# A change to a kernel

A Trainium2 kernel in Tile for eight cores. Each change is traced through the code before it is run; then its result is given, and at the end why.

## The inputs

From the reference program:

~~~python
D_MODEL = 1024
BATCH = 1
SEQ = 256
DEPTH = 1
DEC_BATCH = 1
DEC_SEQ = 1024
PAST_LEN = 256
GRID_W = 64
NA_HEADS = 8
NA_HEAD_DIM = D_MODEL // 16
NA_WIDTH = NA_HEADS * NA_HEAD_DIM
NA_KH = 8
NA_KW = 16
POOL_WINDOWS = (2, 4, 8, 16)
POOL_GROUPS = 4
POOL_WIDTH = D_MODEL // 4
POOL_GROUP_DIM = POOL_WIDTH // POOL_GROUPS
CONV_WIDTH = D_MODEL // 4
CONV_K = 31
N_BRANCH = 3
N_IN = 3 * NA_WIDTH + POOL_WIDTH + 2 * CONV_WIDTH + N_BRANCH * D_MODEL
FFN_HIDDEN = ((8 * D_MODEL + 3 * 256 - 1) // (3 * 256)) * 256
N_MOD = 6
EPS = 1e-6
NEG_INF = -1e30
kernel_name = "hybrid_na_pool_conv_prefix_dit_step"
_drawn_inputs = setup_float32
def setup_float32(seed: int = 0) -> dict:
    key = jax.random.key(0)
    ks = jax.random.split(key, 32)
    def nrm(k, shape, scale):
        return scale * jax.random.normal(k, shape, jnp.float32)
    D = D_MODEL
    kv_shape = (DEC_BATCH, DEPTH, PAST_LEN, NA_HEADS, NA_HEAD_DIM)
    return {
        "x_prompt": nrm(ks[0], (BATCH, SEQ, D), 1.0),
        "x_sample": nrm(ks[1], (DEC_BATCH, DEC_SEQ, D), 1.0),
        "cache_k": nrm(ks[2], kv_shape, 1.0),
        "cache_v": nrm(ks[3], kv_shape, 1.0),
        "c": nrm(ks[4], (DEC_BATCH, D), 1.0),
        "c_ctx": nrm(ks[5], (D,), 1.0),
        "w_mod": nrm(ks[6], (DEPTH, D, N_MOD * D), 0.5 * D ** -0.5),
        "b_mod": nrm(ks[7], (DEPTH, N_MOD * D), 0.02),
        "norm1_g": 1.0 + nrm(ks[8], (DEPTH, D), 0.05),
        "norm2_g": 1.0 + nrm(ks[9], (DEPTH, D), 0.05),
        "w_in": nrm(ks[10], (DEPTH, D, N_IN), D ** -0.5),
        "b_gate": nrm(ks[11], (DEPTH, N_BRANCH * D), 0.02),
        "rpb": nrm(ks[12], (DEPTH, NA_HEADS, 2 * NA_KH - 1, 2 * NA_KW - 1), 0.1),
        "w_oa": nrm(ks[13], (DEPTH, NA_WIDTH, D), NA_WIDTH ** -0.5),
        "w_pool": nrm(ks[14], (DEPTH, POOL_GROUPS, POOL_GROUP_DIM, POOL_GROUP_DIM), POOL_GROUP_DIM ** -0.5),
        "pool_scale": 1.0 + nrm(ks[15], (DEPTH, POOL_WIDTH), 0.05),
        "w_ob": nrm(ks[16], (DEPTH, POOL_WIDTH, D), POOL_WIDTH ** -0.5),
        "w_dw": nrm(ks[17], (DEPTH, CONV_K, CONV_WIDTH), CONV_K ** -0.5),
        "b_dw": nrm(ks[18], (DEPTH, CONV_WIDTH), 0.02),
        "conv_norm_g": 1.0 + nrm(ks[19], (DEPTH, CONV_WIDTH), 0.05),
        "conv_norm_b": nrm(ks[20], (DEPTH, CONV_WIDTH), 0.02),
        "w_oc": nrm(ks[21], (DEPTH, CONV_WIDTH, D), CONV_WIDTH ** -0.5),
        "w_out": nrm(ks[22], (DEPTH, D, D), D ** -0.5),
        "w_gu": nrm(ks[23], (DEPTH, D, 2 * FFN_HIDDEN), D ** -0.5),
        "w_down": nrm(ks[24], (DEPTH, FFN_HIDDEN, D), FFN_HIDDEN ** -0.5),
        "final_g": 1.0 + nrm(ks[25], (D,), 0.05),
    }
def setup_float32(seed=0):
    import zlib
    import numpy as np
    out = dict(_drawn_inputs(seed))
    spreads = {}
    factors = {'cache_k': 6.071,
     'cache_v': 5.044,
     'norm2_g': 3.706,
     'b_gate': 8.0,
     'rpb': 64.0,
     'pool_scale': 7.856,
     'b_dw': 8.0,
     'conv_norm_g': 8.0,
     'conv_norm_b': 33.991}
    for name, (base, spread) in spreads.items():
        noise = np.random.default_rng([zlib.crc32(name.encode()), seed]).standard_normal(out[name].shape)
        drawn = base * np.exp(spread * noise) if base else spread * noise
        out[name] = __import__('jax').numpy.asarray(drawn.astype(out[name].dtype))
    for name, factor in factors.items():
        out[name] = (out[name] * factor).astype(out[name].dtype)
    return out
def setup_inputs():
    return {k: jnp.asarray(v).astype(jnp.bfloat16) for k, v in setup_float32(0).items()}
~~~

## The kernel

This version passes the check below. Parts that the changes do not touch are left out, as marked.

~~~python
import numpy as np
from concourse import bass, mybir
from concourse.masks import make_identity
from concourse.replica_groups import (
    PhysicalAddress,
    get_dma_mask_from_physical,
    logical_to_physical_core_id,
)
from concourse.kernels.custom_comms.mesh import tile_mesh_allgather_device
BF = mybir.dt.bfloat16
F32 = mybir.dt.float32
ALU = mybir.AluOpType
AF = mybir.ActivationFunctionType
AX = mybir.AxisListType
GROUPS = [list(range(8))]
NEG = -1e30
NW = 21
def input_shard_spec():
    eight = ("core_a", "core_b", "hbm")
    return {
        "cache_k": (None, None, None, eight, None),
        "cache_v": (None, None, None, eight, None),
        "rpb": (None, eight, None, None),
    }
# ... lines 25 to 43 left out
def kernel(tc, ins, outs):
    nc = tc.nc
    V, S, G, T = nc.vector, nc.scalar, nc.gpsimd, nc.tensor
# ... lines 47 to 51 left out
    rpad_d = nc.dram_tensor("rpad_d", [15, 128], BF)
# ... lines 53 to 56 left out
    PE = mybir.EngineType.PE
    sync_dep = mybir.DependencyInfo(mybir.DependencyClass.Sync, mybir.DependencyReason.DATA)
    with tc.tile_pool(name="c", bufs=1) as cp, \
         tc.tile_pool(name="w", bufs=NW) as wpool, \
         tc.tile_pool(name="t", bufs=2) as tp, \
         tc.tile_pool(name="ps", bufs=1, space=bass.MemoryType.PSUM) as pp, \
         tc.manual_schedule(engines={PE, mybir.EngineType.Activation, mybir.EngineType.DVE, mybir.EngineType.SP}):
        def mm():
            return pp.tile([128, 512], F32, name="mm", tag="mm", bufs=3)
        def mmb():
            return pp.tile([128, 1024], BF, name="mmb", tag="mm", bufs=3)
        def mm2():
            return pp.tile([128, 1024], F32, name="sp", tag="sp", bufs=2)
        issued = []
        def wload(src, shape, after=None):
            t = wpool.tile(shape, BF, name="wt", tag="w")
            d = nc.sync.dma_start(out=t[:], in_=src)
            if len(issued) >= 3:
                tc.add_manual_dep(d.ins, issued[-3].ins.name, sync_dep, reason="queue depth")
            if after is not None:
                tc.add_manual_dep(d.ins, after.ins.name, sync_dep, reason="exchange first")
            issued.append(d)
            return t
        def win_tile(c0, after=None):
            return wload(w_in[:, c0:c0 + 256].rearrange("(k p) n -> p k n", p=128), [128, 8, 256], after)
        def all_to_all(out, src, name):
            with tc.collective(replica_groups=GROUPS, shared_outs=[out], sems=1, stream=name) as cc:
                inc = cc.remote_dma_broadcast_einops(out, src, remote_sem=cc.sems[0], rearrange="R P S F -> S P R F")
                cc.wait_inc(cc.sems[0], inc, acquire=[out])
                return cc.last_trigger
        cT = cp.tile([128, 2, 8], BF, name="cT")
        S.dma_start(out=cT[:, 0, :], in_=ins["c"][0].rearrange("(p j) -> p j", j=8))
        S.dma_start(out=cT[:, 1, :], in_=ins["c_ctx"][:].rearrange("(p j) -> p j", j=8))
        early = cp.tile([128, 8192], BF, name="early", tag="gat2")
# ... lines 91 to 96 left out
        xc32 = cp.tile([32, 1024], BF, name="xc32")
# ... lines 98 to 102 left out
        idb = cp.tile([128, 128], BF, name="idb")
        make_identity(nc, idb[:])
        mhalf = cp.tile([128, 1], F32, name="mhalf")
        V.memset(mhalf[:], -0.5)
        epsc = cp.tile([128, 1], F32, name="epsc")
        V.memset(epsc[:], 1e-6)
        warm = cp.tile([1, 1], F32, name="warm")
        S.activation(warm[:], epsc[0:1, :], AF.Tanh)
        o256 = cp.tile([128, 128], BF, name="o256")
        V.memset(o256[:], 1.0 / 256)
        o1024 = cp.tile([128, 128], BF, name="o1024")
        V.memset(o1024[:], 1.0 / 1024)
        onef = cp.tile([128, 128], F32, name="onef")
        V.memset(onef[:], 1.0)
        wbd = cp.tile([128, 2, 128], BF, name="wbd")
        V.memset(wbd[:], 0.0)
        rp = cp.tile([15, 128], BF, name="rp")
        V.memset(rp[:], 0.0)
        bb = cp.tile([128, 16, 64], BF, name="bb", tag="bb")
        V.memset(bb[:], 0.0)
        cth = cp.tile([128, 2, 8], F32, name="cth")
        S.activation(cth[:], cT[:], AF.Tanh, scale=0.5)
        vra = cp.tile([56, 128], BF, name="vra")
        S.dma_start(out=vra[0:8, :], in_=ins["norm1_g"][0].rearrange("(a p) -> a p", p=128))
        S.dma_start(out=vra[8:56, :], in_=ins["b_mod"][0].rearrange("(a p) -> a p", p=128))
        sT = cp.tile([128, 2, 8], BF, name="sT")
        V.scalar_tensor_tensor(sT[:], cth[:], 1.0, cT[:], op0=ALU.add, op1=ALU.mult)
        def heat(n):
            w_ = pp.tile([128, 8, 128], BF, name="heat", tag="pt")
            for i in range(n):
                T.transpose(w_[:, i % 8, :], idb[:], idb[:])
        recv = cp.tile([128, 8, 480], BF, name="recv", tag="recv")
        V.memset(recv[64:128, :, :], 0.0)
        heat(32)
        def norm1a(src, n, nm):
            ss = cp.tile([n, 1], F32, name="ss" + nm)
            S.activation(junk[0:n, :], src, AF.Square, accum_out=ss[:])
            return ss
        def norm1(src, dst, n, nm, ss=None):
            ss = norm1a(src, n, nm) if ss is None else ss
            V.tensor_scalar(ss[:], ss[:], 1.0 / 1024, 1e-6, op0=ALU.mult, op1=ALU.add)
            r = cp.tile([n, 1], F32, name="rs" + nm)
            pw_ = G.tensor_tensor(r[:], ss[:], mhalf[0:n, :], op=ALU.pow)
            V.tensor_scalar_mul(dst, src, r[:, 0:1])
            return pw_
        def modcols(wts, nb, name):
            ps = mm()
            for b in range(nb):
                for j in range(8):
                    T.matmul(ps[:, 2 * b:2 * b + 2], wts[b // 2][:, j, 128 * (b % 2):128 * (b % 2) + 128], sT[:, :, j],
                             start=(j == 0), stop=(j == 7))
            m = cp.tile([128, 2 * nb], F32, name=name)
            ev = V.tensor_scalar_mul(m[:], ps[:, 0:2 * nb], 0.5)
            al = cp.tile([128, 8, 2 * nb], F32, name=name + "a")
            tile_mesh_allgather_device(tc, al[:], m[:], "R p f -> S p R f", replica_groups=GROUPS, stream=name)
            return al[:].rearrange("p r (b q) -> p (r b) q", q=2), ev
        def two(v):
            return v.unsqueeze(2).to_broadcast((128, v.shape[1], 2))
# ... lines 161 to 164 left out
        vr = cp.tile([110, 128], BF, name="vr")
        row = 0
        vdmas = []
        for nm in ("norm2_g", "b_gate", "b_dw", "conv_norm_g", "conv_norm_b", "pool_scale"):
# ... lines 169 to 171 left out
        vdmas.append(G.dma_start(out=vr[40:102, :], in_=ins["w_dw"][0].rearrange("k (c p) -> (k c) p", p=128)))
        vdmas.append(G.dma_start(out=vr[102:110, :], in_=ins["final_g"][:].rearrange("(a p) -> a p", p=128)))
        for d in vdmas:
            tc.add_manual_dep(d.ins, pwc.ins.name, sync_dep, reason="later")
# ... lines 176 to 178 left out
        vta = cp.tile([128, 56], F32, name="vta")
        V.tensor_copy(vta[:], pva[:, 0:56])
        bmt = vta[:, 8:56]
        B1 = cp.tile([128, 8], F32, name="B1")
        V.scalar_tensor_tensor(B1[:], bmt[:, 8:16], 1.0, vta[:, 0:8], op0=ALU.add, op1=ALU.mult)
        wq.append(win_tile(256 * 1, ev1))
        hm = cp.tile([128, 2], F32, name="hm")
# ... lines 186 to 188 left out
        kcr = cp.tile([128, 2, 64], BF, name="kcr")
# ... lines 190 to 192 left out
        neg = cp.tile([128, 192], F32, name="neg")
        nc.sync.dma_start(out=neg[:], in_=neg_d[:, :])
        wq.append(win_tile(256 * 4))
        vc = cp.tile([128, 2, 64], BF, name="vc")
# ... lines 197 to 204 left out
        for k0 in (0, 4):
            ph = mmb()
            phs.append(ph)
            for k in range(k0, k0 + 4):
                T.transpose(ph[:, (k - k0) * 128:(k - k0) * 128 + 128], xn[:, 128 * k:128 * k + 128], idb[:])
        phc = mmb()
        for k in range(8):
            T.transpose(phc[:, 32 * k:32 * k + 32], xnc[:, 128 * k:128 * k + 128], idb[0:32, 0:32])
        heat(22)
        s1 = cp.tile([128, 8, 2], F32, name="s1")
        A1 = cp.tile([128, 8, 2], F32, name="A1")
        V.tensor_tensor(A1[:], a1[:, 8:16, :], two(vta[:, 0:8]), op=ALU.mult)
        V.tensor_tensor(A1[:], A1[:], two(B1[:]), op=ALU.add)
        V.tensor_tensor(s1[:], a1[:, 0:8, :], two(bmt[:, 0:8]), op=ALU.add)
        for k in range(4):
            a, b = (k, k + 4)
            o = 128 * k
            V.tensor_scalar(hT[:, a, 32:160], phs[0][:, o:o + 128], A1[:, a, 0:1], s1[:, a, 0:1], op0=ALU.mult, op1=ALU.add)
            S.activation(hT[:, b, 32:160], phs[1][:, o:o + 128], AF.Identity, scale=A1[:, b, 0:1], bias=s1[:, b, 0:1])
        hc = cp.tile([128, 8, 32], F32, name="hc", tag="th")
        V.tensor_tensor(hc[:], phc[:, 0:256].rearrange("p (k n) -> p k n", k=8), A1[:, :, 1:2].to_broadcast((128, 8, 32)), op=ALU.mult)
        V.tensor_tensor(hT[:, :, 160:192], hc[:], s1[:, :, 1:2].to_broadcast((128, 8, 32)), op=ALU.add)
        send = cp.tile([64, 8, 480], BF, name="send", tag="send")
        def qkv(t):
            ps = mm()
            pv2 = ps[:, 0:320].rearrange("p (b n) -> p b n", b=2)
            for b in range(2):
# ... lines 232 to 235 left out
            for h in range(2):
                dst = send[:, h0 + h:h0 + h + 3:2, o:o + 160]
                s_ = pv2[64 * h:64 * h + 64, :, :]
                ev = S.mul(dst, s_, 0.125) if t < 2 else S.copy(dst, s_)
            return ev
        norm1(xh, xnh, 64, "h", ssh)
# ... lines 242 to 247 left out
        for i, c in enumerate((0, 16, 192, 208)):
            q = 1 - i % 2
            dst = hT[:, :, c:c + 16]
            V.tensor_tensor(dst, phv[:, :, 16 * i:16 * i + 16], A1[:, :, q:q + 1].to_broadcast((128, 8, 16)), op=ALU.mult)
            V.tensor_tensor(dst, dst, s1[:, :, q:q + 1].to_broadcast((128, 8, 16)), op=ALU.add)
        V.tensor_scalar_mul(hT[:, :, 0:32], hT[:, :, 0:32], hm[:, 0:1])
        V.tensor_scalar_mul(hT[:, :, 192:224], hT[:, :, 192:224], hm[:, 1:2])
# ... lines 255 to 258 left out
        vt = cp.tile([128, 110], F32, name="vt")
        V.tensor_copy(vt[:], pv[:, 0:110])
        V.tensor_scalar_mul(vt[:, 8:32], vt[:, 8:32], 0.5)
        V.tensor_scalar_mul(vt[:, 34:38], vt[:, 34:38], 0.5)
        V.tensor_scalar_mul(vt[:, 40:102], vt[:, 40:102], 0.5)
        arena = cp.tile([128, 8192], BF, name="arena", tag="gat1")
        dg = arena[:, 0:3968].rearrange("p (k n) -> p k n", k=31)
        gt = arena[:, 4096:7936].rearrange("p (k n) -> p k n", k=24)
        for k0 in range(0, 31, 8):
            n = min(8, 31 - k0)
            G.tensor_tensor(dg[:, k0:k0 + n, :], idb[:].unsqueeze(1).to_broadcast((128, n, 128)),
                            vt[:, 41 + 2 * k0:40 + 2 * (k0 + n):2].unsqueeze(2).to_broadcast((128, n, 128)), op=ALU.mult)
        kcT = cp.tile([128, 256], BF, name="kcT")
        V.memset(kcT[64:128, :], 0.0)
# ... lines 273 to 278 left out
        all_to_all(recv[0:64, :, :], send[:], "qkv")
        gorder = [4, 5, 6, 7, 8, 9, 10, 11, 0, 1, 2, 3]
        wg = {gorder[0]: win_tile(2304 + 256 * gorder[0], sent)}
        wc[0] = win_tile(1536)
        wg[gorder[1]] = win_tile(2304 + 256 * gorder[1])
        for g in range(4):
            h = g % 2
            nc.sync.dma_start(out=wbd[64 * h:64 * h + 64, g // 2, 64 * h:64 * h + 64], in_=ins["w_pool"][0, g])
        rc = cp.tile([128, 2, 160], F32, name="rc")
        nc.sync.dma_start(out=rc[:], in_=rc_d[bass.ds(pid, 1), :, :, :].rearrange("o p c t -> (o p) c t"))
        wg.update({t: win_tile(2304 + 256 * t) for t in gorder[2:8]})
        wob = wload(ins["w_ob"][0].rearrange("(k p) n -> p k n", p=128), [128, 2, 1024])
        woc = wload(ins["w_oc"][0].rearrange("(k p) n -> p k n", p=128), [128, 2, 1024])
        for t in gorder[8:]:
            wg[t] = win_tile(2304 + 256 * t)
        wm2 = wload(wmod[:, bass.ds(pid * 512 + 2048, 256)].rearrange("(p j) n -> p j n", j=8), [128, 8, 256])
        wm3 = wload(wmod[:, bass.ds(pid * 512 + 2304, 256)].rearrange("(p j) n -> p j n", j=8), [128, 8, 256])
        woa = [wload(ins["w_oa"][0][256 * i:256 * i + 256, :].rearrange("(k p) n -> p k n", p=128), [128, 2, 1024]) for i in range(2)]
        wo = [wload(ins["w_out"][0][:, 256 * t:256 * t + 256].rearrange("(k p) n -> p k n", p=128), [128, 8, 256]) for t in range(4)]
        flip = cp.tile([128, 128], BF, name="flip")
        V.tensor_copy(flip[:], neg[:, 64:192])
        V.tensor_tensor(bb[:], bb[:], neg[:, 0:64].unsqueeze(1).to_broadcast((128, 16, 64)), op=ALU.add)
        bbi = cp.tile([128, 10, 64], BF, name="bbi")
        V.tensor_copy(bbi[:, 0:9, :], bb[:, 3:12, :])
# ... lines 303 to 305 left out
        def proj224(w):
            ps = mm()
            o = ps[:, 0:448].rearrange("p (b n) -> p b n", b=2)
            for b in range(2):
                for k in range(8):
                    T.matmul(o[:, b, :], w[:, k, 128 * b:128 * b + 128], hT[:, k, :], start=(k == 0), stop=(k == 7))
            return o
# ... lines 313 to 315 left out
        th = cp.tile([128, 2, 224], F32, name="th", tag="th")
        S.activation(th[:], cg, AF.Tanh, scale=0.5)
        hw = cp.tile([128, 2, 224], BF, name="hw")
        for (a, o, n) in segs:
            V.scalar_tensor_tensor(hw[:, :, o:o + n], th[:, :, a:a + n], 1.0, ca[:, :, a:a + n], op0=ALU.add, op1=ALU.mult)
        kvo = cp.tile([32, 1024], BF, name="kvo", tag="kvo")
        def new_kv():
            pkv = mmb()
            for kind in range(2):
                for h in range(8):
                    o = 512 * kind + 64 * h
                    c = 160 * (kind + 1) + 128
                    T.transpose(pkv[0:32, o:o + 64], send[:, h, c:c + 32], idb[0:64, 0:64])
            S.copy(kvo[:], pkv[0:32, :])
        xT = cp.tile([128, 8, 160], BF, name="xT", tag="xT")
        def residual():
            for k0 in (0, 4):
                ph = mmb()
                for k in range(k0, k0 + 4):
                    o = (k - k0) * 160
                    cs = slice(128 * k, 128 * k + 128)
                    T.transpose(ph[:, o:o + 128], xl[:, cs], idb[:])
                    T.transpose(ph[:, o + 128:o + 160], xc32[:, cs], idb[0:32, 0:32])
                S.copy(xT[:, k0:k0 + 4, :].rearrange("p k n -> p (k n)"), ph[:, 0:640])
        def gate(t):
            ps = mm()
            for b in range(2):
                for k in range(8):
                    T.matmul(ps[:, 160 * b:160 * b + 160], wg[t][:, k, 128 * b:128 * b + 128], hT[:, k, 32:192], start=(k == 0), stop=(k == 7))
            for b in range(2):
                i = 2 * t + b
                S.activation(gt[:, i, :], ps[:, 160 * b:160 * b + 160], AF.Tanh, scale=0.5, bias=vt[:, 8 + i:9 + i])
        def pool_mix():
            s2 = cp.tile([128, 2, 224], F32, name="s2")
            G.tensor_tensor(s2[:, :, 0:223], pw[:, :, 0:223], pw[:, :, 1:224], op=ALU.add)
            s4 = cp.tile([128, 2, 224], F32, name="s4")
            G.tensor_tensor(s4[:, :, 0:221], s2[:, :, 0:221], s2[:, :, 2:223], op=ALU.add)
            s8 = cp.tile([128, 224], F32, name="s8")
            G.tensor_tensor(s8[:, 0:217], s4[:, 1, 0:217], s4[:, 1, 4:221], op=ALU.add)
            s16 = cp.tile([128, 224], F32, name="s16")
            G.tensor_tensor(s16[:, 0:209], s8[:, 0:209], s8[:, 8:217], op=ALU.add)
            po_ = cp.tile([128, 2, 160], F32, name="po_")
            for (o, n, c) in ((16, 128, 0), (176, 32, 128)):
                for g, w in enumerate((2, 4, 8, 16)):
                    ph = slice(64 * (g % 2), 64 * (g % 2) + 64)
                    i = o - w // 2
                    s_ = (s2[ph, 0, i:i + n], s4[ph, 0, i:i + n], s8[ph, i:i + n], s16[ph, i:i + n])[g]
                    G.tensor_tensor(po_[ph, g // 2, c:c + n], s_, rc[ph, g // 2, c:c + n], op=ALU.mult)
            pl = cp.tile([128, 2, 160], BF, name="pl")
            for (o, n, c) in ((16, 128, 0), (176, 32, 128)):
                G.tensor_tensor(pl[:, :, c:c + n], po_[:, :, c:c + n], pw[:, :, o:o + n], op=ALU.subtract)
            return pl
        acc = cp.tile([128, 2, 192], F32, name="acc")
        acc2 = cp.tile([128, 192], F32, name="acc2")
        def conv0(ks):
            for k in ks:
                a = acc2[:] if k % 2 else acc[:, 0, :]
                w = vt[:, 40 + 2 * k:41 + 2 * k]
                if k == 0:
                    V.tensor_scalar(a, hw[:, 0, 1:193], w, vt[:, 32:33], op0=ALU.mult, op1=ALU.add)
                elif k == 1:
                    V.tensor_scalar(a, hw[:, 0, 2:194], w, None, op0=ALU.mult)
                else:
                    V.scalar_tensor_tensor(a, hw[:, 0, k + 1:k + 193], w, a, op0=ALU.mult, op1=ALU.add)
                if k == 30:
                    V.tensor_tensor(acc[:, 0, :], acc[:, 0, :], acc2[:], op=ALU.add)
        def conv1():
            ps = mm()
            for k in range(31):
                T.matmul(ps[:, 0:192], dg[:, k, :], hw[:, 1, k + 1:k + 193], start=(k == 0), stop=(k == 30))
            S.activation(acc[:, 1, :], ps[:, 0:192], AF.Identity, bias=vt[:, 33:34])
        vtok = cp.tile([128, 10, 64], BF, name="vtok")
        vcx = cp.tile([128, 3, 256], BF, name="vcx")
        for i in range(3):
            V.tensor_copy(vcx[:, i, :].rearrange("p (r n) -> p r n", r=8), recv[:, :, 160 * i + 128:160 * i + 160])
        pvv = mmb()
        for r in range(8):
            T.transpose(pvv[:, 64 * r:64 * r + 64], recv[0:64, r, 320:448], idb[0:64, 0:64])
# ... lines 394 to 396 left out
        osend = cp.tile([128, 8, 64], BF, name="osend")
        csend = cp.tile([32, 8, 64], BF, name="csend")
        def scores(r):
            sp = mm2()
            if r < 8:
                edge = r in (0, 1, 6, 7)
                j0 = (0, 0, 0, 1, 2, 3, 4, 4)[r]
                nl = 512 if edge else 640
                q = recv[:, r, 0:128]
                bias = bb[:, 2 * j0 - 2 * r + 7:2 * j0 - 2 * r + 15, :] if edge else bbi[:, 0:8, :]
                T.matmul(sp[:, nl:nl + 256], q, kcT[:], start=True, stop=True)
                T.matmul(sp[:, 0:512], q, recv[:, j0:j0 + 4, 160:288], start=True, stop=False)
                if not edge:
                    T.matmul(sp[:, 512:640], q, recv[:, j0 + 4, 160:288], start=True, stop=False)
                    T.matmul(sp[:, 512:640], flip[:], bbi[:, 8:10, :].rearrange("p a b -> p (a b)"), start=False, stop=True)
                T.matmul(sp[:, 0:512], flip[:], bias.rearrange("p a b -> p (a b)"), start=False, stop=True)
                n = nl + 256
                kb = [(128 * i, vtok[:, j0 + i, :]) for i in range(nl // 128)]
                kb += [(nl + 128 * i, vc[:, i, :]) for i in range(2)]
            else:
                a = r - 8
                n = 256
                T.matmul(sp[:, 0:256], vcx[:, 0, 128 * a:128 * a + 128], vcx[:, 1, :], start=True, stop=True)
                kb = [(128 * i, vtok[:, 8 + i, :]) for i in range(2)]
            mx = tp.tile([128, 1], F32, name="mx")
            V.tensor_reduce(mx[:], sp[:, 0:n], axis=AX.X, op=ALU.max, negate=True)
            p = tp.tile([128, 896], BF, name="p")
            sm = tp.tile([128, 1], F32, name="sm", bufs=3)
            S.activation(p[:, 0:n], sp[:, 0:n], AF.Exp, bias=mx[:], accum_out=sm[:])
            return r, p, sm, kb
        def turn(st):
            r, p, sm, kb = st
            pt = pp.tile([128, 8, 128], BF, name="pt", tag="pt")
            for i, (c, _) in enumerate(kb):
                T.transpose(pt[:, i, :], p[:, c:c + 128], idb[:])
            pts = tp.tile([128, 7, 128], BF, name="pts")
            nk = len(kb)
            S.copy(pts[:, 0:nk, :], pt[:, 0:nk, :])
            return r, pts, sm, kb
        def weigh(st):
            r, pts, sm, kb = st
            po = mm()
            for i, (c, v) in enumerate(kb):
                T.matmul(po[:, 0:64], pts[:, i, :], v, start=(i == 0), stop=(i == len(kb) - 1))
            ri = tp.tile([128, 1], F32, name="ri", bufs=3)
            V.reciprocal(ri[:], sm[:])
            if r < 8:
                return V.tensor_scalar_mul(osend[:, r, :], po[:, 0:64], ri[:])
            else:
                for i in range(4):
                    ps_ = slice(32 * i, 32 * i + 32)
                    V.tensor_scalar_mul(csend[:, 4 * (r - 8) + i, :], po[ps_, 0:64], ri[ps_, :])
        zb = cp.tile([128, 2, 160], BF, name="zb")
        def pool_out():
            ps = mm()
            for b in range(2):
                T.matmul(ps[:, 160 * b:160 * b + 160], wbd[:, b, :], pl[:, b, :], start=True, stop=True)
            for b in range(2):
                S.mul(zb[:, b, :], ps[:, 160 * b:160 * b + 160], vt[:, 38 + b:39 + b])
        hb = cp.tile([128, 2, 160], BF, name="hb")
        xc = cp.tile([128, 2, 160], F32, name="xc")
        xq = cp.tile([128, 2, 160], BF, name="xq")
        def conv_cast():
            S.copy(hb[:, :, 0:128], acc[:, :, 0:128])
            S.copy(hb[:, :, 128:160], acc[:, :, 160:192])
        def conv_mean():
            pmean = mm()
            for b in range(2):
                T.matmul(pmean[:, 0:160], o256[:], hb[:, b, :], start=(b == 0), stop=(b == 1))
            for (a, c, n) in ((0, 0, 128), (160, 128, 32)):
                V.tensor_tensor(xc[:, :, c:c + n], acc[:, :, a:a + n], pmean[:, c:c + n].unsqueeze(1).to_broadcast((128, 2, n)), op=ALU.subtract)
            S.activation(xq[:], xc[:], AF.Square)
        dl = cp.tile([128, 128], F32, name="dl")
        dc = cp.tile([32, 32], F32, name="dc")
        def conv_var():
            pvar = mm()
            for (q, c, n) in ((0, 0, 128), (1, 128, 32)):
                for b in range(2):
                    T.matmul(pvar[0:n, q:q + 1], xq[:, b, c:c + n], o256[:, 0:1], start=(b == 0), stop=(b == 1))
            for (q, n, d) in ((0, 128, dl), (1, 32, dc)):
                v = cp.tile([n, 1], F32, name=f"cv{q}")
                V.tensor_scalar(v[:], pvar[0:n, q:q + 1], 1e-6, None, op0=ALU.add)
                r = cp.tile([n, 1], F32, name=f"cr{q}")
                G.tensor_tensor(r[:], v[:], mhalf[0:n, :], op=ALU.pow)
                V.tensor_scalar_mul(d[:], idb[0:n, 0:n], r[:])
        sc = cp.tile([128, 2, 160], BF, name="sc")
        def conv_out():
            prv = mm()
            T.matmul(prv[:, 0:128], onef[:], dl[:], start=True, stop=True)
            T.matmul(prv[:, 128:160], onef[0:32, :], dc[:], start=True, stop=True)
            yn = cp.tile([128, 2, 160], F32, name="yn")
            tn = cp.tile([128, 2, 160], F32, name="tn")
            V.tensor_tensor(xc[:], xc[:], prv[:, 0:160].unsqueeze(1).to_broadcast((128, 2, 160)), op=ALU.mult)
            for b in range(2):
                V.tensor_scalar(yn[:, b, :], xc[:, b, :], vt[:, 34 + b:35 + b], vt[:, 36 + b:37 + b], op0=ALU.mult, op1=ALU.add)
            S.activation(tn[:], yn[:], AF.Tanh)
            V.scalar_tensor_tensor(sc[:], tn[:], 1.0, yn[:], op0=ALU.add, op1=ALU.mult)
        tbc = cp.tile([128, 8, 160], BF, name="tbc", tag="tbc")
        def pair(ps):
            return ps[:, 0:320].rearrange("p (m n) -> p m n", m=2)
        def side(b, m0):
            w, y = ((wob, zb), (woc, sc))[b]
            ps = mm()
            for m in (m0, m0 + 1):
                for k in range(2):
                    T.matmul(pair(ps)[:, m - m0, :], w[:, k, 128 * m:128 * m + 128], y[:, k, :], start=(k == 0), stop=(k == 1))
            g_ = gt[:, 8 + 8 * b + m0:10 + 8 * b + m0, :]
            if b == 0:
                V.scalar_tensor_tensor(tbc[:, m0:m0 + 2, :], g_, 1.0, pair(ps), op0=ALU.add, op1=ALU.mult)
            else:
                t3 = tp.tile([128, 2, 160], BF, name="t3", bufs=2)
                V.scalar_tensor_tensor(t3[:], g_, 1.0, pair(ps), op0=ALU.add, op1=ALU.mult)
                V.tensor_tensor(tbc[:, m0:m0 + 2, :], tbc[:, m0:m0 + 2, :], t3[:], op=ALU.add)
        hg1 = cp.tile([128, 8, 2], F32, name="hg1")
        s2_ = cp.tile([128, 8, 2], F32, name="s2_")
        A2 = cp.tile([128, 8, 2], F32, name="A2")
        g2 = cp.tile([128, 8, 2], F32, name="g2")
        def mod2(a2):
            V.tensor_tensor(hg1[:], a2[:, 0:8, :], two(bmt[:, 16:24]), op=ALU.add)
            V.tensor_tensor(s2_[:], a2[:, 8:16, :], two(bmt[:, 24:32]), op=ALU.add)
            V.tensor_tensor(A2[:], a2[:, 16:24, :], two(bmt[:, 32:40]), op=ALU.add)
            V.tensor_tensor(g2[:], a2[:, 24:32, :], two(bmt[:, 40:48]), op=ALU.add)
            V.tensor_scalar_mul(hg1[:], hg1[:], 0.5)
            V.scalar_tensor_tensor(A2[:], A2[:], 1.0, two(vt[:, 0:8]), op0=ALU.add, op1=ALU.mult)
        yrec = cp.tile([128, 8, 64], BF, name="yrec")
        crec = cp.tile([32, 8, 64], BF, name="crec")
        order = [8, 9, 0, 1, 2, 3, 4, 5, 6, 7]
        st = scores(order[0])
        prev = None
        for i, r in enumerate(order):
            nxt = scores(order[i + 1]) if i < 9 else None
            conv0(range(5 * i, min(31, 5 * i + 5)))
            if i == 0:
                conv1()
            if i == 8:
                conv_mean()
                a2, _ = modcols([wm2, wm3], 4, "m2")
            if i == 6:
                pool_out()
            if 1 <= i <= 8:
                gate(gorder[i - 1])
            if i == 1:
                pw = cp.tile([128, 2, 224], F32, name="pw")
                pin = proj224(wc[0])
                for (a, o, n) in segs:
                    S.copy(pw[:, :, o:o + n], pin[:, :, a:a + n])
                pl = pool_mix()
            if i == 9:
                side(0, 0)
                conv_var()
            if prev is not None:
                weigh(prev)
            if i == 2:
                all_to_all(crec[:], csend[:], "oc")
            prev = turn(st)
            st = nxt
            if i == 7:
                conv_cast()
            if i == 8:
                gate(gorder[8])
        side(0, 2)
        side(0, 4)
        sent = weigh(prev)
        all_to_all(yrec[:], osend[:], "o")
        conv_out()
        side(0, 6)
        gate(gorder[9])
        for m0 in range(0, 8, 2):
            side(1, m0)
        gate(gorder[10])
        mod2(a2)
        gate(gorder[11])
        residual()
        new_kv()
        chunks = ((0, 0, 64), (0, 64, 64), (1, 128, 32))
        dl2 = cp.tile([1, 1], F32, name="dl2")
        S.activation(dl2[:], gt[0:1, 7, 0:1], AF.Square)
        S.activation(dl2[:], dl2[:], AF.Sqrt)
        yT = cp.tile([128, 4, 160], BF, name="yT")
        def turn_ctx():
            py = mmb()
            for k in range(4):
                T.transpose(py[:, 32 * k:32 * k + 32], crec[:, 2 * k:2 * k + 2, :].rearrange("p h d -> p (h d)"), idb[0:32, 0:32])
            S.copy(yT[:, :, 128:160], py[:, 0:128].rearrange("p (k n) -> p k n", k=4))
        def turn_lat():
            for k0 in (0, 2):
                py = mmb()
                for k in (k0, k0 + 1):
                    T.transpose(py[:, 128 * (k - k0):128 * (k - k0) + 128], yrec[:, 2 * k:2 * k + 2, :].rearrange("p h d -> p (h d)"), idb[:])
                src = py[:, 0:256].rearrange("p (k n) -> p k n", k=2)
                if k0:
                    S.copy(yT[:, k0:k0 + 2, 0:128], src)
                else:
                    V.tensor_copy(yT[:, k0:k0 + 2, 0:128], src)
        mg = cp.tile([128, 8, 160], BF, name="mg", tag="mg")
        def merge(ci):
            q, c, n = chunks[ci]
            ps = mm()
            pv_ = ps[:, 0:8 * n].rearrange("p (m n) -> p m n", m=8)
            for m in range(8):
                for k in range(4):
                    T.matmul(pv_[:, m, :], woa[k // 2][:, k % 2, 128 * m:128 * m + 128], yT[:, k, c:c + n], start=(k == 0), stop=(k == 3))
            ta = tp.tile([128, 8, 64], BF, name="ta", bufs=2)
            V.scalar_tensor_tensor(ta[:, :, 0:n], gt[:, 0:8, c:c + n], 1.0, pv_, op0=ALU.add, op1=ALU.mult)
            V.tensor_tensor(mg[:, :, c:c + n], ta[:, :, 0:n], tbc[:, :, c:c + n], op=ALU.add)
        xm = cp.tile([128, 8, 160], F32, name="xm")
        sx = cp.tile([128, 2048], BF, name="sx", tag="send")
        xsq = sx[:, 0:1280].rearrange("p (m n) -> p m n", m=8)
        zrow = sx[0:1, 1280:1792]
        V.memset(zrow, 0.0)
        h2 = cp.tile([128, 8, 160], BF, name="h2")
        def wout(ci, h):
            q, c, n = chunks[ci]
            ps = mm()
            for m in range(4 * h, 4 * h + 4):
                for k in range(8):
                    T.matmul(ps[:, n * (m % 4):n * (m % 4) + n], wo[m // 2][:, k, 128 * (m % 2):128 * (m % 2) + 128], mg[:, k, c:c + n], start=(k == 0), stop=(k == 7))
            for m in range(4 * h, 4 * h + 4):
                V.scalar_tensor_tensor(xm[:, m, c:c + n], ps[:, n * (m % 4):n * (m % 4) + n], hg1[:, m, q:q + 1], xT[:, m, c:c + n], op0=ALU.mult, op1=ALU.add)
            S.activation(xsq[:, 4 * h:4 * h + 4, c:c + n], xm[:, 4 * h:4 * h + 4, c:c + n], AF.Square)
        def rstd(ci, nm):
            q, c, n = chunks[ci]
            pss = mm() if nm == "n2" else pp.tile([128, 512], F32, name="pss", tag="pt")
            for m in range(8):
                T.matmul(pss[0:n, 0:1], xsq[:, m, c:c + n], o1024[:, 0:1], start=(m == 0), stop=(m == 7))
            v = cp.tile([n, 1], F32, name=f"{nm}v{ci}")
            S.activation(v[:], pss[0:n, 0:1], AF.Sqrt, bias=epsc[0:n, :])
            r = cp.tile([n, 1], F32, name=f"{nm}r{ci}")
            V.reciprocal(r[:], v[:])
            return r
        def sumsq(ci):
            q, c, n = chunks[ci]
            pss = mm()
            for m in range(8):
                T.matmul(pss[:, 0:n], o1024[:], xsq[:, m, c:c + n], start=(m == 0), stop=(m == 7))
            r = cp.tile([128, n], F32, name=f"n2r{ci}")
            S.activation(r[:], pss[:, 0:n], AF.Sqrt, bias=epsc[:])
            V.reciprocal(r[:], r[:])
            return r
        def norm2(ci, d):
            q, c, n = chunks[ci]
            for h in range(2):
                ms = slice(4 * h, 4 * h + 4)
                xr = tp.tile([128, 4, 64], F32, name="xr", bufs=2)
                V.tensor_tensor(xr[:, :, 0:n], xm[:, ms, c:c + n], d[:].unsqueeze(1).to_broadcast((128, 4, n)), op=ALU.mult)
                for m in range(4 * h, 4 * h + 4):
                    if m % 2:
                        V.tensor_scalar(h2[:, m, c:c + n], xr[:, m % 4, 0:n], A2[:, m, q:q + 1], s2_[:, m, q:q + 1], op0=ALU.mult, op1=ALU.add)
                    else:
                        S.activation(h2[:, m, c:c + n], xr[:, m % 4, 0:n], AF.Identity, scale=A2[:, m, q:q + 1], bias=s2_[:, m, q:q + 1])
        turn_ctx()
        merge(2)
        turn_lat()
        wout(2, 0)
        merge(0)
        wout(2, 1)
        merge(1)
        d2 = sumsq(2)
        wout(0, 0)
        wout(0, 1)
        norm2(2, d2)
        wout(1, 0)
        d0 = sumsq(0)
        wout(1, 1)
        gu = cp.tile([128, 22, 160], BF, name="gu", tag="recv")
        wgu = ins["w_gu"][0]
        def ffn_mm(pab, ws, c, n):
            for (w, o) in ws:
                for b in range(2):
                    for k in range(8):
                        T.matmul(pab[:, o + 160 * b + c:o + 160 * b + c + n], w[:, k, 128 * b:128 * b + 128], h2[:, k, c:c + n], start=(k == 0), stop=(k == 7))
        def glu(t, pab):
            sl = tp.tile([128, 320], F32, name="sl")
            S.activation(sl[:], pab[:, 0:320], AF.Silu)
            V.tensor_tensor(gu[:, 2 * t:2 * t + 2, :].rearrange("p b n -> p (b n)"), sl[:], pab[:, 512:832], op=ALU.mult)
        ND = 3
        wd = []
        accs = []
        def open_acc():
            for _ in chunks:
                ps = mm()
                T.matmul(ps[:], zrow[:, 0:128], zrow, start=True, stop=False)
                accs.append(ps)
        def down(t, ci):
            q, c, n = chunks[ci]
            pv_ = accs[ci][:, 0:8 * n].rearrange("p (m n) -> p m n", m=8)
            for m in range(8):
                for k in range(2):
                    T.matmul(pv_[:, m, :], wd[t][:, k, 128 * m:128 * m + 128], gu[:, 2 * t + k, c:c + n],
                             start=False, stop=(t == 10 and m == 7 and k == 1))
        for t in range(11):
            wa = wload(wgu[:, 256 * t:256 * t + 256].rearrange("(k p) n -> p k n", p=128), [128, 8, 256], sent if t == 0 else None)
            wb = wload(wgu[:, 2816 + 256 * t:2816 + 256 * t + 256].rearrange("(k p) n -> p k n", p=128), [128, 8, 256])
            wd.append(wload(ins["w_down"][0][256 * t:256 * t + 256, :].rearrange("(k p) n -> p k n", p=128), [128, 2, 1024]))
            if t == 0:
                first = (wa, wb)
                continue
            pab = mm2()
            ws = ((wa, 0), (wb, 512))
            if t == 1:
                pab0 = mm2()
                ws0 = ((first[0], 0), (first[1], 512))
                ffn_mm(pab0, ws0, 128, 32)
                norm2(0, d0)
# ... lines 701 to 708 left out
                ffn_mm(pab, ws, 64, 64)
            else:
                ffn_mm(pab, ws, 0, 160)
            glu(t, pab)
            if t == 1:
                open_acc()
            if t - 1 < ND:
                for ci in range(3):
                    down(t - 1, ci)
        S.activation(dl2[:], gu[0:1, 21, 159:160], AF.Square)
        S.activation(dl2[:], dl2[:], AF.Sqrt)
        xo = cp.tile([128, 8, 160], BF, name="xo", tag="mg")
        xg = cp.tile([128, 8, 160], BF, name="xg", tag="xT")
        def finish(ci):
            q, c, n = chunks[ci]
            for t in range(ND, 11):
                down(t, ci)
            pv_ = accs[ci][:, 0:8 * n].rearrange("p (m n) -> p m n", m=8)
            for h in range(2):
                ms = slice(4 * h, 4 * h + 4)
                for m in range(4):
                    V.scalar_tensor_tensor(xo[:, 4 * h + m, c:c + n], pv_[:, 4 * h + m, :], g2[:, 4 * h + m, q:q + 1], xm[:, 4 * h + m, c:c + n], op0=ALU.mult, op1=ALU.add)
                S.activation(xsq[:, ms, c:c + n], xo[:, ms, c:c + n], AF.Square)
                V.tensor_tensor(xg[:, ms, c:c + n], xo[:, ms, c:c + n], vt[:, 102 + 4 * h:106 + 4 * h].unsqueeze(2).to_broadcast((128, 4, n)), op=ALU.mult)
        def last(ci):
            q, c, n = chunks[ci]
            ss = rstd(ci, "n3")
            yo = cp.tile([n, 1024], BF, name=f"yo{ci}", tag=("yo", "bb", "tbc")[ci])
            for h in range(2):
                pt = pp.tile([128, 2048], BF, name="ptl", tag="sp", bufs=2)
                for m in range(4):
                    T.transpose(pt[0:n, 128 * m:128 * m + 128], xg[:, 4 * h + m, c:c + n], idb[:])
                if h:
                    S.mul(yo[:, 512:1024], pt[0:n, 0:512], ss[:, 0:1])
                else:
                    V.tensor_scalar_mul(yo[:, 0:512], pt[0:n, 0:512], ss[:, 0:1])
            yos.append(yo)
        yos = []
# ... lines 747 to 752 left out
        ga = cp.tile([128, 8192], BF, name="ga", tag="gat2")
        gb = cp.tile([128, 4096], BF, name="gb", tag="gat1")
# ... lines 755 to 761 left out
        with tc.collective(replica_groups=GROUPS, shared_outs=[ga[:], gb[:]], sems=4, stream="out") as cc:
            for arm in tc.SwitchCoreId([mybir.EngineType.Pool, mybir.EngineType.SP]):
# ... lines 764 to 774 left out
                if rank == 0:
                    for i, (src, dst, n) in enumerate(parts):
                        cc.wait_inc(cc.sems[i], total, acquire=[dst])
                        if i == 0:
                            for kind in range(2):
                                nc.sync.dma_start(out=outs[2 + kind][0, 0].rearrange("(s p) h d -> p s (h d)", p=128),
                                                  in_=dst[:, :, 512 * kind:512 * kind + 512])
                        elif i == 3:
                            nc.sync.dma_start(out=outs[0][0].rearrange("(s p) d -> p s d", p=128), in_=dst)
                        else:
# ... lines 785 to 787 left out
~~~

## The check

Each version is built for the chip and then run in the instruction-level simulator with its race detector on. The run must end, and the outputs must be finite and agree with the reference within bounds. A version can fail by a data race, a semaphore race, a deadlock, NaN or inf, wrong values, a read of memory that it has not written, or a refusal by the build. The simulator fills memory that was never written with NaN and refuses most reads of bytes that still belong to an earlier tile. Tile gives a tile its slot at its first write; tiles of one tag take their slots in the order in which the code first writes them, while other ready work may be reordered; a deadlock over slots is found when the kernel is built.

## Change 1, to the kernel above

~~~diff
--- before.py
+++ after.py
@@ -328,8 +328,8 @@
                     T.transpose(pkv[0:32, o:o + 64], send[:, h, c:c + 32], idb[0:64, 0:64])
             S.copy(kvo[:], pkv[0:32, :])
         xT = cp.tile([128, 8, 160], BF, name="xT", tag="xT")
-        def residual():
-            for k0 in (0, 4):
+        def residual(ks):
+            for k0 in ks:
                 ph = mmb()
                 for k in range(k0, k0 + 4):
                     o = (k - k0) * 160
@@ -368,17 +368,25 @@
         acc = cp.tile([128, 2, 192], F32, name="acc")
         acc2 = cp.tile([128, 192], F32, name="acc2")
         def conv0(ks):
+            a = acc[:, 0, :]
             for k in ks:
-                a = acc2[:] if k % 2 else acc[:, 0, :]
                 w = vt[:, 40 + 2 * k:41 + 2 * k]
                 if k == 0:
                     V.tensor_scalar(a, hw[:, 0, 1:193], w, vt[:, 32:33], op0=ALU.mult, op1=ALU.add)
-                elif k == 1:
-                    V.tensor_scalar(a, hw[:, 0, 2:194], w, None, op0=ALU.mult)
                 else:
                     V.scalar_tensor_tensor(a, hw[:, 0, k + 1:k + 193], w, a, op0=ALU.mult, op1=ALU.add)
-                if k == 30:
-                    V.tensor_tensor(acc[:, 0, :], acc[:, 0, :], acc2[:], op=ALU.add)
+        def conv0_pool(k0, first):
+            pr = cp.tile([128, 6, 192], F32, name="pr", tag="xm")
+            h_ = hw[:, 0, k0 + 1:k0 + 193]
+            win = bass.AP(tensor=h_.tensor, offset=h_.offset, ap=[list(h_.ap[0]), [1, 6], [1, 192]])
+            G.tensor_tensor(pr[:], win, vt[:, 40 + 2 * k0:51 + 2 * k0:2].unsqueeze(2).to_broadcast((128, 6, 192)), op=ALU.mult)
+            G.tensor_tensor(pr[:, 0:3, :], pr[:, 0:3, :], pr[:, 3:6, :], op=ALU.add)
+            G.tensor_tensor(pr[:, 0, :], pr[:, 0, :], pr[:, 1, :], op=ALU.add)
+            if first:
+                G.tensor_tensor(acc2[:], pr[:, 0, :], pr[:, 2, :], op=ALU.add)
+            else:
+                G.tensor_tensor(pr[:, 0, :], pr[:, 0, :], pr[:, 2, :], op=ALU.add)
+                G.tensor_tensor(acc2[:], acc2[:], pr[:, 0, :], op=ALU.add)
         def conv1():
             ps = mm()
             for k in range(31):
@@ -457,15 +465,16 @@
         xc = cp.tile([128, 2, 160], F32, name="xc")
         xq = cp.tile([128, 2, 160], BF, name="xq")
         def conv_cast():
-            S.copy(hb[:, :, 0:128], acc[:, :, 0:128])
-            S.copy(hb[:, :, 128:160], acc[:, :, 160:192])
+            G.tensor_tensor(acc[:, 0, :], acc[:, 0, :], acc2[:], op=ALU.add)
+            G.tensor_copy(hb[:, :, 0:128], acc[:, :, 0:128])
+            G.tensor_copy(hb[:, :, 128:160], acc[:, :, 160:192])
         def conv_mean():
             pmean = mm()
             for b in range(2):
                 T.matmul(pmean[:, 0:160], o256[:], hb[:, b, :], start=(b == 0), stop=(b == 1))
             for (a, c, n) in ((0, 0, 128), (160, 128, 32)):
                 V.tensor_tensor(xc[:, :, c:c + n], acc[:, :, a:a + n], pmean[:, c:c + n].unsqueeze(1).to_broadcast((128, 2, n)), op=ALU.subtract)
-            S.activation(xq[:], xc[:], AF.Square)
+            G.tensor_tensor(xq[:], xc[:], xc[:], op=ALU.mult)
         dl = cp.tile([128, 128], F32, name="dl")
         dc = cp.tile([32, 32], F32, name="dc")
         def conv_var():
@@ -525,49 +534,55 @@
         prev = None
         for i, r in enumerate(order):
             nxt = scores(order[i + 1]) if i < 9 else None
-            conv0(range(5 * i, min(31, 5 * i + 5)))
+            conv0(range(4 * i, min(19, 4 * i + 4)))
             if i == 0:
+                conv0_pool(19, True)
+                conv0_pool(25, False)
                 conv1()
-            if i == 8:
-                conv_mean()
-                a2, _ = modcols([wm2, wm3], 4, "m2")
-            if i == 6:
-                pool_out()
-            if 1 <= i <= 8:
-                gate(gorder[i - 1])
             if i == 1:
+                gate(gorder[0])
                 pw = cp.tile([128, 2, 224], F32, name="pw")
                 pin = proj224(wc[0])
                 for (a, o, n) in segs:
                     S.copy(pw[:, :, o:o + n], pin[:, :, a:a + n])
                 pl = pool_mix()
+            if 2 <= i <= 8:
+                gate(gorder[i - 1])
+            if i == 5:
+                pool_out()
+                conv_cast()
+            if i == 6:
+                conv_mean()
+            if i == 7:
+                conv_var()
+                side(0, 0)
+            if i == 8:
+                a2, _ = modcols([wm2, wm3], 4, "m2")
+                conv_out()
             if i == 9:
-                side(0, 0)
-                conv_var()
+                side(0, 2)
+                side(0, 4)
             if prev is not None:
                 weigh(prev)
             if i == 2:
                 all_to_all(crec[:], csend[:], "oc")
             prev = turn(st)
             st = nxt
-            if i == 7:
-                conv_cast()
             if i == 8:
                 gate(gorder[8])
-        side(0, 2)
-        side(0, 4)
+        side(0, 6)
+        side(1, 0)
         sent = weigh(prev)
         all_to_all(yrec[:], osend[:], "o")
-        conv_out()
-        side(0, 6)
+        side(1, 2)
+        side(1, 4)
+        side(1, 6)
         gate(gorder[9])
-        for m0 in range(0, 8, 2):
-            side(1, m0)
+        residual((0,))
         gate(gorder[10])
+        gate(gorder[11])
+        residual((4,))
         mod2(a2)
-        gate(gorder[11])
-        residual()
-        new_kv()
         chunks = ((0, 0, 64), (0, 64, 64), (1, 128, 32))
         dl2 = cp.tile([1, 1], F32, name="dl2")
         S.activation(dl2[:], gt[0:1, 7, 0:1], AF.Square)
@@ -599,11 +614,11 @@
             ta = tp.tile([128, 8, 64], BF, name="ta", bufs=2)
             V.scalar_tensor_tensor(ta[:, :, 0:n], gt[:, 0:8, c:c + n], 1.0, pv_, op0=ALU.add, op1=ALU.mult)
             V.tensor_tensor(mg[:, :, c:c + n], ta[:, :, 0:n], tbc[:, :, c:c + n], op=ALU.add)
-        xm = cp.tile([128, 8, 160], F32, name="xm")
+        xm = cp.tile([128, 8, 160], F32, name="xm", tag="xm")
         sx = cp.tile([128, 2048], BF, name="sx", tag="send")
         xsq = sx[:, 0:1280].rearrange("p (m n) -> p m n", m=8)
         zrow = sx[0:1, 1280:1792]
-        V.memset(zrow, 0.0)
+        G.memset(zrow, 0.0)
         h2 = cp.tile([128, 8, 160], BF, name="h2")
         def wout(ci, h):
             q, c, n = chunks[ci]
@@ -616,7 +631,7 @@
             S.activation(xsq[:, 4 * h:4 * h + 4, c:c + n], xm[:, 4 * h:4 * h + 4, c:c + n], AF.Square)
         def rstd(ci, nm):
             q, c, n = chunks[ci]
-            pss = mm() if nm == "n2" else pp.tile([128, 512], F32, name="pss", tag="pt")
+            pss = pp.tile([128, 512], F32, name="pss", tag="pt")
             for m in range(8):
                 T.matmul(pss[0:n, 0:1], xsq[:, m, c:c + n], o1024[:, 0:1], start=(m == 0), stop=(m == 7))
             v = cp.tile([n, 1], F32, name=f"{nm}v{ci}")
@@ -646,6 +661,7 @@
                         S.activation(h2[:, m, c:c + n], xr[:, m % 4, 0:n], AF.Identity, scale=A2[:, m, q:q + 1], bias=s2_[:, m, q:q + 1])
         turn_ctx()
         merge(2)
+        new_kv()
         turn_lat()
         wout(2, 0)
         merge(0)
@@ -656,8 +672,8 @@
         wout(0, 1)
         norm2(2, d2)
         wout(1, 0)
+        wout(1, 1)
         d0 = sumsq(0)
-        wout(1, 1)
         gu = cp.tile([128, 22, 160], BF, name="gu", tag="recv")
         wgu = ins["w_gu"][0]
         def ffn_mm(pab, ws, c, n):
~~~

### Trace

1. The hunks, in order.
 - `residual(ks)`: now takes one k0 per call. Tag "mm", tile `xT`.
 - `conv0`: one chain in `acc[:, 0, :]`. New `conv0_pool` on GpSimd: `pr` (tag "xm"), a hand-built window over `hw`, `vt` columns, `acc2`.
 - `conv_cast`: the sum of `acc` and `acc2`, and the copies to `hb`, go to GpSimd. `conv_mean`: the square into `xq` goes to GpSimd.
 - Main loop: taps 0 to 18 on VectorE; `pool_out`, `conv_cast`, `conv_mean`, `conv_var`, `conv_out` and the `side` calls move earlier. After the loop, `side`, `residual`, `gate` and `mod2` are reordered and `new_kv()` is removed.
 - `xm` gets tag "xm". The memset of `zrow` moves to GpSimd.
 - `rstd`: always tag "pt". `new_kv()` now follows `merge(2)`. `sumsq(0)` follows `wout(1, 1)`.

2. Taps. `range(4 * i, min(19, 4 * i + 4))` gives 0–3 at i=0, 8–11 at i=2, 16–18 at i=4, and `range(20, 19)`, empty, at i=5. GpSimd takes k0=19 (19–24) and k0=25 (25–30). Together that is 31 taps, each once. The weights `vt[:, 40 + 2 * k0:51 + 2 * k0:2]` are columns 78,80,…,88 and 90,…,100: six each, matching `40 + 2 * k`. The bias enters once, at k=0.

3. Window bounds. Element (j, t) of `win` is at `hw[:, 0, k0 + 1 + j + t]`. For k0=19 the largest column is 20+5+191=216; for k0=25 it is 26+5+191=222. The row of plane 0 ends at 223, so nothing crosses into plane 1. Dim 0 is taken from `h_.ap[0]`, so it steps one row, and the later dims step by one element. The Trainium skill (SBUF page) requires partitions to come from dim 0 alone, and this pattern keeps that. Repeated elements occur only in a source.

4. Does the hand-built pattern lose the dependency on `hw`? It carries `h_.tensor` and `h_.offset`, so it names the same tensor, and the writes of `hw` by `V.scalar_tensor_tensor` stand earlier in the code. `segs` is set in left-out lines, but columns 1–222 of `hw` were already read by `conv0` and `conv1` through k=30. Nothing printed breaks the tracking.

5. Reduction. `pr[:, 0:3] += pr[:, 3:6]`, then slice 0 adds slice 1, then slice 2. With `first` the result is written to `acc2`; otherwise it is added. Six products are summed once per call, and `acc2` is written before it is read. Input and output of the in-place adds coincide exactly. Every operand is SBUF; the shapes [128, 6, 192] and [128, 192] agree. Each instruction keeps the same partitions for input and output, so each Q7 core reads only its own 16 partitions, and the warning on the GPSIMD page about consecutive Pool instructions does not bite; Tile adds its own waits too.

6. Tag "xm" with one slot. The writers are pr(19), pr(25), then `xm` in `wout(2, 0)`. The last read of pr(19) is the write of `acc2`, before pr(25) begins; pr(25) ends with the second add into `acc2`, which `conv_cast` needs, long before `wout`. `pr` is 4608 bytes per partition and `xm` is 5120, so the slot does not grow.

7. `conv_cast` at i=5. `conv0` ended at i=4; `acc[:, 1, :]` came from `conv1` at i=0. GpSimd adds into `acc[:, 0, :]`, then copies `acc` to `hb`; `conv_mean` at i=6 reads both `hb` and the summed `acc`. `acc2` is 192 wide like `acc[:, 0, :]`. No PSUM operand reaches GpSimd: `xc`, `xq`, `acc` and `hb` are all SBUF, and `pmean` stays with VectorE.

8. Chain order. `conv_var` at i=7 reads `xq` from i=6 and fills `dl`, `dc`; `conv_out` at i=8 reads them and writes `sc`; `side(1, 0)` runs after the loop. `zb` is written by `pool_out` at i=5 from `pl` of i=1, before `side(0, 0)` at i=7. Gates: `side(0, m0)` reads `gt` 8–15, that is gates 4–7, issued at i=1–4. `side(1, m0)` reads `gt` 16–23, gates 8–11, issued at i=5–8. Each `side(0, m0)` precedes `side(1, m0)` on `tbc`. `merge` needs gates 0–3: `gate(gorder[8])` at i=8 and three after the loop. All are present.

9. Weight slots. From `wg[gorder[0]]` on, the loads are wg0, wc0, wg1–wg7 (9), wob and woc (11), four gates (15), wm2 and wm3 (17), woa (19), wo (23). With 21 slots only the last two, `wo[2]` and `wo[3]`, need releases from this group, and the gate and `proj224(wc[0])` at i=1 give those. `wob`, needed at i=7, is the tenth. Using `wob` and `woc` sooner only frees slots sooner.

10. PSUM tag "mm", three slots. Each moved block consumes its tile right after producing it: `prv`, `pvar`, `pmean`, the `side` tiles, `ph`, `pkv`. At most one lives at a time in code order, so the in-order PE, ScalarE and VectorE streams have no cycle. VectorE in `conv_var` waits for the GpSimd power, which depends only on an earlier VectorE write. `accs` takes all three in `open_acc`, as the later `rstd` uses "pt" in either version for "n3".

11. The slot "send". `sx` shares it: its first write in the code, `G.memset(zrow, 0.0)`, now precedes `new_kv()`, which still reads `send[:, h, c:c + 32]`. Could the memset wait for a release that lies behind it? The release of `send` needs the PE transposes of `new_kv`. The engines listed in `tc.manual_schedule` are PE, Activation, DVE and SP; Pool is not among them. The memset waits on its own and other ready GpSimd work may pass it. On PE the order is `turn_ctx`, `merge(2)`, `new_kv`, and none of these reads `sx`. On ScalarE the first `xsq` write is in `wout(2, 0)`, after `S.copy(kvo[:], pkv[0:32, :])`. On VectorE nothing before `wout` touches `sx`.

12. So the transposes run, `send` is released, and `sx` gets its slot from the memset or the `xsq` square. On VectorE, still ordered by code, the memset would have blocked `merge(2)`'s evacuation and stalled `new_kv`; the engine change removes that cycle. `zrow` is read only in `open_acc`, and its columns 1280–1791 are disjoint from `xsq`. The suspicion closes.

13. Remaining places. `residual((0,))` and `residual((4,))` cover both halves of `xT` before `wout`. `mod2(a2)` runs after its gather and before `wout` and `norm2`. `sumsq(0)` still follows both `wout(0, h)` and precedes `norm2(0, d0)`. `kvo` is written long before the final gather in left-out lines. Collective order stays "oc", "m2", "o", alike on all cores.

14. Weighing. No fault was followed to the end. The riskiest new access is the write of `sx` ahead of the last read of `send`; the `manual_schedule` line without Pool closes it. Second is the hand-built window, closed by its bound of 222 in a row of 224. The remaining doubt is how the builder handles these two, with a deadlock as the likeliest failure. A pass is forecast.

Verdict before the run: it passes the check (chance of passing: 84 in 100).

### Result

The version passed the check.

## Why change 1 passed

A near version deadlocked:

~~~text
concourse.bass_interp.DeadlockException: Deadlock detected!
Tile gb_3130 (needed by I-3132, InstRemoteDMABroadcastHostgenTriggerAnt from kernel.py::778) is waiting for a slot of tag 'gat1' of pool 'c' (bufs=1); all of that tag's slots are held by arena_455.
Tile sx_1442 (needed by I-1443, InstMemset from kernel.py::621) is waiting for a slot of tag 'send' of pool 'c' (bufs=1); all of that tag's slots are held by send_348.
[cut]
~~~

From that version to this one:

~~~diff
--- before.py
+++ after.py
@@ -619,5 +619,5 @@
         xsq = sx[:, 0:1280].rearrange("p (m n) -> p m n", m=8)
         zrow = sx[0:1, 1280:1792]
-        V.memset(zrow, 0.0)
+        G.memset(zrow, 0.0)
         h2 = cp.tile([128, 8, 160], BF, name="h2")
         def wout(ci, h):
@@ -662,4 +662,5 @@
         turn_ctx()
         merge(2)
+        new_kv()
         turn_lat()
         wout(2, 0)
@@ -674,5 +675,4 @@
         wout(1, 1)
         d0 = sumsq(0)
-        new_kv()
         gu = cp.tile([128, 22, 160], BF, name="gu", tag="recv")
         wgu = ins["w_gu"][0]
~~~

The change could most easily have broken at slot "send". `send` is last read by the transposes in `new_kv()`. `sx` shares its single slot, and its first write, the `zrow` memset, stands before that call in the code.

The near version kept `V.memset(zrow, 0.0)` and called `new_kv()` after `d0 = sumsq(0)`. Its message names `sx` waiting at a memset for the slot held by `send`. The other half follows from the code: VectorE, under `tc.manual_schedule`, keeps code order, so the blocked memset holds up `merge(2)`'s writes of `mg`. The matmuls of `wout(2, 0)` read `mg`, and `new_kv()` stands behind them on TensorE. The `gb` wait is likely a consequence, as `arena` holds `gt`, still read by `merge`.

Here `new_kv()` follows `merge(2)`. TensorE reaches it after `turn_ctx` and `merge(2)`'s matmuls, none of which needs `sx` or `mg`. `pkv` takes another of three "mm" slots and ScalarE empties it, so `send` is released. `G.memset` also takes the wait off VectorE.

The move appears to decide: with the late call and a GpSimd memset, `sumsq(2)` would still need `xsq` before `new_kv()` (not run).

The rule is that, when all of a tag's slots are held, as the message puts it, a tile waits for its slot until a holder's last access, read or write, has finished.

On a chip. No chip run of this version is shown, and a pass in the simulator leaves that open.

The trace in hindsight. The forecast was right. Step 11 decided it: the TensorE order `turn_ctx`, `merge(2)`, `new_kv` reaches the release without `sx`.

Step 12 is false in "stalled `new_kv`; the engine change removes that cycle". A VectorE memset would block `merge(2)`'s evacuation, but that holds one of three "mm" slots; `pkv` takes another, emptied by `S.copy(kvo[:], pkv[0:32, :])`, so `new_kv` proceeds (not run).

Step 14 is false in "the `manual_schedule` line without Pool closes it": the placement of `new_kv()` before `wout(2, 0)` does.

Step 4 (`segs`) and step 13 (the final gather) leaned on left-out lines. The pass settles in the simulator the hand-built window and the "xm" sharing.

To carry over. When a last reader of a tile moves later in a kernel whose engines keep code order, list what its engine must finish first, and check that none of it needs the tile that takes over the slot, directly or through another engine's queue.
